# A change to a kernel

A Trainium2 kernel in Tile. Each change is traced through the code before it is run; then its result is given, and at the end why.

## The inputs

From the reference program:

~~~python
D_MODEL = 2048
BATCH = 1
SEQ = 512
DEPTH = 1
CHUNK = 64
N_META = 16
D_RWKV = 1024
RWKV_HEAD = 64
N_RWKV_HEADS = D_RWKV // RWKV_HEAD
D_DECAY_LORA = 64
D_AAA_LORA = 64
D_CONV = 1024
CONV_GROUP = 64
CONV_WIDTH = 3
RMS_EPS = 1e-6
LNX_EPS = 64e-5
RW_COLS = 4 * D_RWKV + D_DECAY_LORA + D_AAA_LORA
CV_COLS = 4 * D_CONV
IN_COLS = RW_COLS + CV_COLS
D_MIX = D_RWKV + D_CONV
kernel_name = "hymba_rwkv7_shortconv_block"
_drawn_inputs = setup_inputs
def setup_inputs(seed: int = 0) -> dict:
    key = jax.random.key(seed)
    ks = jax.random.split(key, 20)
    f32 = jnp.float32
    x = jax.random.normal(ks[0], (BATCH, SEQ, D_MODEL), f32)
    meta_tokens = jax.random.normal(ks[1], (N_META, D_MODEL), f32)
    norm_in_g = 1.0 + 0.05 * jax.random.normal(ks[2], (DEPTH, D_MODEL), f32)
    w_in = jax.random.normal(ks[3], (DEPTH, D_MODEL, IN_COLS), f32) * D_MODEL ** -0.5
    mu_shift = jax.random.uniform(ks[4], (DEPTH, RW_COLS), f32)
    w0 = jax.random.uniform(ks[5], (DEPTH, D_RWKV), f32, minval=-6.0, maxval=1.0)
    w_lora_up = jax.random.normal(ks[6], (DEPTH, D_DECAY_LORA, D_RWKV), f32) * D_DECAY_LORA ** -0.5
    a0 = 0.1 * jax.random.normal(ks[7], (DEPTH, D_RWKV), f32)
    a_lora_up = jax.random.normal(ks[8], (DEPTH, D_AAA_LORA, D_RWKV), f32) * D_AAA_LORA ** -0.5
    k_k = 0.85 + 0.05 * jax.random.normal(ks[9], (DEPTH, D_RWKV), f32)
    k_a = 1.0 + 0.05 * jax.random.normal(ks[10], (DEPTH, D_RWKV), f32)
    r_k = 0.1 * jax.random.normal(ks[11], (DEPTH, N_RWKV_HEADS, RWKV_HEAD), f32)
    lnx_g = 1.0 + 0.05 * jax.random.normal(ks[12], (DEPTH, D_RWKV), f32)
    lnx_b = 0.01 * jax.random.normal(ks[13], (DEPTH, D_RWKV), f32)
    conv_w = jax.random.normal(ks[14], (DEPTH, CONV_WIDTH, D_CONV), f32) * CONV_WIDTH ** -0.5
    w_out = jax.random.normal(ks[15], (DEPTH, D_MIX, D_MODEL), f32) * D_MIX ** -0.5
    norm_f_g = 1.0 + 0.05 * jax.random.normal(ks[16], (D_MODEL,), f32)
    return {"x": x, "meta_tokens": meta_tokens, "norm_in_g": norm_in_g, "w_in": w_in,
            "mu_shift": mu_shift, "w0": w0, "w_lora_up": w_lora_up, "a0": a0,
            "a_lora_up": a_lora_up, "k_k": k_k, "k_a": k_a, "r_k": r_k,
            "lnx_g": lnx_g, "lnx_b": lnx_b, "conv_w": conv_w, "w_out": w_out,
            "norm_f_g": norm_f_g}
def setup_inputs(seed=0):
    import zlib
    import numpy as np
    out = dict(_drawn_inputs(seed))
    spreads = {}
    factors = {'w_lora_up': 3.754,
     'a0': 5.063,
     'k_k': 12.272,
     'k_a': 3.761,
     'lnx_g': 3.981,
     'lnx_b': 28.445}
    for name, (base, spread) in spreads.items():
        noise = np.random.default_rng([zlib.crc32(name.encode()), seed]).standard_normal(out[name].shape)
        drawn = base * np.exp(spread * noise) if base else spread * noise
        out[name] = __import__('jax').numpy.asarray(drawn.astype(out[name].dtype))
    for name, factor in factors.items():
        out[name] = (out[name] * factor).astype(out[name].dtype)
    return out
~~~

## The kernel

This version passes the check below. Parts that the changes do not touch are left out, as marked.

~~~python
from contextlib import ExitStack, nullcontext
import numpy as np
import concourse.bass as bass
import concourse.tile as tile
from concourse import mybir
from concourse._compat import with_exitstack
F32 = mybir.dt.float32
F32R = mybir.dt.float32r
I32 = mybir.dt.int32
AF = mybir.ActivationFunctionType
ALU = mybir.AluOpType
AX = mybir.AxisListType
PSUM = bass.MemoryType.PSUM
DRAM = bass.MemoryType.DRAM
P = 128
# ... lines 16 to 20 left out
CH = 64
NCH = SEQ // CH + 1
LP = NCH * CH
NPAIR = 8
# ... lines 25 to 32 left out
OPW = 6 * CH
O_AR, O_KK, O_BR, O_X = 0, 128, 256, 320
SCR = NCH * 8 * BLK + 64
FW = dict(
    evac=34, start=1062, lora=2200, gram=8800, meta={0: 2000}, gram_b=13500, gram2=5500, misc=2000, v=2000, vt=1000, solve=24500, more={0: 5500, 2: 2400},
    tr=3200, lev=3000, cp=4200, out=1500, begin=19500, p=2900, u=2900, s=4200, mid=1000, last=3700, mix=2600,
# ... lines 39 to 63 left out
def shift_of(what, i, part):
# ... lines 65 to 70 left out
def hymba_kernel(ctx: ExitStack, tc: tile.TileContext, xt, xtok, front, w_in, w_out, pv, lup, cst, msk, gf, out):
# ... lines 72 to 83 left out
    opd = [dp.tile([NCH * P * OPW], F32, tag=f"opd{j}", name=f"opd{j}", bufs=1) for j in range(NPAIR)]
# ... lines 85 to 133 left out
    keep = ctx.enter_context(tc.tile_pool(name="keep", bufs=1, side="right"))
# ... lines 135 to 151 left out
    pi = ph1.enter_context(tc.tile_pool(name="pi", bufs=1, space=PSUM))
# ... lines 153 to 162 left out
    pwarm = pi.tile([P, 512], F32, tag="ser", name="pwarm")
# ... lines 164 to 179 left out
    def split_x(kt, cols=slice(0, L)):
        gain = ng[:, kt : kt + 1]
        nc.scalar.activation(xh[:, kt, cols], raw[kt][:, cols], AF.Copy, scale=gain)
# ... lines 183 to 195 left out
    def split_piece(n, a, t):
        hi, lo = quarters[2 * n]
        cols = slice(a, a + t.shape[1])
# ... lines 199 to 221 left out
    with tc.manual_schedule(engines={mybir.EngineType.DVE, mybir.EngineType.Activation}):
        split_piece(0, 0, fr[0][:, KT : KT + P])
        split_x(0, slice(0, 272))
        split_x(0, slice(272, L))
# ... lines 226 to 308 left out
    def steps(ps, ranges, k4, q, ks=range(4), rs_=range(2)):
        hi, lo = quarters[q]
        for r, (a, b) in enumerate(ranges):
            if r not in rs_:
                continue
            for k in ks:
                kt = 4 * k4 + k
                w = slice(k * P, (k + 1) * P)
# ... lines 317 to 321 left out
    def banks(ranges, name, pool, tag):
        return [pool.tile([P, b - a], F32, tag=tag, name=f"ps_{name}_{r}") for r, (a, b) in enumerate(ranges)]
    def next_banks():
        what, i = plan[state["tile"] + 1]
        return [pm.tile([P, 512], F32, tag="main", name=f"ps_{what}{i}_{r}") for r in range(2)]
# ... lines 327 to 341 left out
    def scaled(ranges, ps, dst, base):
        if len(ranges) == 2 and ps[0].shape[1] == SEQ // 2:
            n = ps[1].shape[1] - SEQ // 2
            e = (tp if n == 4 else cq).tile([P, n], F32, tag=f"ex{n}", name="ex", bufs=2)
            with ahead():
# ... lines 347 to 360 left out
    def shift_full(ps, m, name, dst):
# ... lines 362 to 365 left out
        nc.scalar.activation(sh, pr[:, 0:L], AF.Copy, scale=col(V_MU, m))
# ... lines 367 to 370 left out
    def shift_real(ps, m, name, dst):
# ... lines 372 to 374 left out
        nc.scalar.activation(sh, pr[:, 1 : SEQ + 1], AF.Copy, scale=col(V_MU, m))
# ... lines 376 to 380 left out
    def gate(g, name):
        th = tm(f"th_{name}")[:, 0:SEQ]
        nc.scalar.activation(th, g, AF.Tanh, scale=0.5)
# ... lines 384 to 397 left out
    def use(what, i, ps):
# ... lines 399 to 416 left out
        elif what == "h":
# ... lines 418 to 424 left out
            nc.scalar.activation(cv, u[:, 0:SEQ], AF.Copy, scale=col(V_CW, i))
# ... lines 426 to 452 left out
    def token_scale_sums():
        pss = pi.tile([P, 8], F32, tag="misc", name="pss")
# ... lines 455 to 464 left out
        nc.gpsimd.tensor_copy(yb, var[:, 1, 0:5].unsqueeze(2).to_broadcast([P, 5, P]))
        return yb
    def token_scale(yb, part):
        prs = pi.tile([P, 512], F32, tag="misc", name="prs")
        if part == 0:
# ... lines 470 to 477 left out
    def mains():
# ... lines 479 to 481 left out
        pd = [pi.tile([P, SEQ], F32, tag="ser", name="ps_B0")]
# ... lines 483 to 493 left out
        for k4 in range(1, 4):
            for n, (ps, rg) in enumerate(four):
# ... lines 496 to 498 left out
                if (k4, n) == (3, 3):
                    for ks, part in ((range(1), 0), (range(1, 3), 4), (range(3, 4), None)):
                        yield from steps(ps, rg, k4, 2 * h + k4 % 2, ks)
                        if part is not None:
                            token_scale(yb, part)
                        if part == 4:
# ... lines 505 to 541 left out
    def fill(ns):
        while ns > 0:
            seen = len(ready)
            t = step()
            if t is None:
                return
            ns -= t
            if len(ready) > seen:
                ns += FW["evac"]
# ... lines 551 to 553 left out
    def low_rank(i, j, up, w0, name, pad):
# ... lines 555 to 557 left out
        for a, b in ((0, 272), (272, L)):
            z = pz.tile([P, b - a], F32, tag="tz", name=f"{name}_{a}")
            nc.tensor.matmul(z, hi[:, j], la[:, j, a:b], start=True, stop=False)
            nc.tensor.matmul(z, lo[:, j], la[:, j, a:b], start=False, stop=True)
            with tc.high_priority(offset=AHEAD):
                if a == 0:
                    nc.scalar.activation(t[:, 0:META], z[:, 0:META], AF.Tanh, bias=w0, scale=0.5)
                    nc.scalar.activation(t[:, CH : 5 * CH], z[:, META:272], AF.Tanh, bias=w0, scale=0.5)
                else:
                    nc.scalar.activation(t[:, 5 * CH : LP], z, AF.Tanh, bias=w0, scale=0.5)
            fill(FW["lora"])
        return t
    def ahead():
        return tc.high_priority(offset=AHEAD)
# ... lines 572 to 587 left out
    heads = [(h, slice(64 * h, 64 * h + 64), slice(64 - 64 * h, 128 - 64 * h)) for h in range(2)]
    place = [(i % 2) * 4 + i // 2 for i in range(NPAIR)]
    dd = keep.tile([P, NCH, NPAIR], F32, name="dd")
    def spot(i, row, rows_n, c0, cn, step, o, n):
        d = opd[i]
        return bass.AP(
            tensor=d.tensor, offset=d.offset + (c0 * P + row) * OPW + o, ap=[[OPW, rows_n], [step * P * OPW, cn], [1, n]]
        )
    def stash(i, src, o, n, row=0, rows_n=P, c0=0, cn=NCH, step=1):
# ... lines 597 to 604 left out
    def prepare(i):
# ... lines 606 to 612 left out
        fill(FW["start"] if i else 6700)
# ... lines 614 to 619 left out
        nc.scalar.activation(e1[:, :, 1 : CH + 1], c3(cc), AF.Exp, scale=ALPHA)
        e2 = tr(f"e2{i}")
        nc.scalar.activation(e2, cc, AF.Exp, scale=-ALPHA)
# ... lines 623 to 636 left out
        nc.gpsimd.tensor_copy(dd[:, :, place[i]], e1[:, :, CH])
# ... lines 638 to 647 left out
        nc.scalar.activation(sq, k, AF.Square, scale=col(V_KK, i))
        rh, rl = split(r, f"rk{i}", SEQ)
        fill(FW["gram_b" if p else "gram"] + FW["meta"].get(i, 0))
# ... lines 651 to 658 left out
        def gram(z, c, c0):
            for h, hs, ho in heads:
                nc.tensor.matmul(
                    z[h][:, c - c0],
                    bk[hs, c, h : h + 2, :].rearrange("p a s -> p (a s)"),
                    ar[hs, c].rearrange("p a s -> p (a s)"),
                    start=True, stop=True,
                )
        def gram_meta():
            z = early or next_banks()
            norms = key_norms(z[0][:, 96 : 96 + NS]) if late else None
            for h, hs, ho in heads:
                nc.tensor.matmul(
                    z[h][:, 0:META],
                    bk[hs, 0, h : h + 2, :].rearrange("p a s -> p (a s)"),
                    ar[hs, 0, 0, 0:META],
# ... lines 675 to 679 left out
            with ahead():
# ... lines 681 to 684 left out
            with ahead():
# ... lines 686 to 696 left out
        def masked(z, c0, c1):
            with ahead():
                for h in range(2):
                    nc.vector.tensor_tensor(
                        out=gt[:, h, c0:c1],
                        in0=z[h],
                        in1=gmask[:, h].unsqueeze(1).to_broadcast([P, c1 - c0, P]),
# ... lines 704 to 710 left out
        zc = [pi.tile([P, 4, P], F32, tag=("misc", "ser")[h], name=f"g{i}_5_{h}") for h in range(2)]
# ... lines 712 to 717 left out
        fill(FW["gram2"] - FW["meta"].get(i, 0))
        zb = pi.tile([P, SEQ], F32, tag="ser", name=f"zb{i}")
# ... lines 720 to 722 left out
        fill(FW["misc"])
# ... lines 724 to 739 left out
        stash_later(1500, i, ar.rearrange("p c a s -> p c (a s)"), O_AR, 2 * CH)
        for h, hs, ho in heads:
            stash_later(5500 + 1000 * h, i, gt[ho, h], O_KK, 2 * CH, 64 * h, 64)
            stash_later(7500 + 1000 * h, i, gt[hs, h, :, CH:P], O_BR, CH, 64 * h, 64)
# ... lines 744 to 794 left out
        for h, hs, ho in heads:
# ... lines 796 to 809 left out
        fill(FW["v"])
# ... lines 811 to 822 left out
        fill(FW["vt"])
        return dict(gt=gt, xT=xT, xo=xo, i=i)
    def invert(two):
        first = two[0]["i"]
        both = range(2)
        fill(FW["solve"] + FW["more"].get(first, 0))
        run_pending(float("inf"))
        xn = [tr(f"xn{t['i']}") for t in two]
        with ahead():
# ... lines 832 to 837 left out
        ts_ = [tr(f"ts{first}_{e}")[:, 0 : 8 * CH].rearrange("p (n s) -> p n s", s=CH) for e in range(2)]
        for t in ts_:
            nc.gpsimd.memset(t, 0.0)
        fill(FW["tr"])
        z = [pz.tile([P, 8, 2, 16], F32, tag="tz", name=f"t{first}_{e}") for e in range(2)]
        for q in both:
            for k in range(4):
                for e, c in ((0, 2 * k + 2), (1, 2 * k + 1)):
                    for h, hs, ho in heads:
                        nc.tensor.matmul(
                            z[e][ho if e else hs, 4 * q + k], two[q]["gt"][hs, h, c, 0:CH],
                            blocks16(xn[q][hs, c * CH : (c + 1) * CH], 0), start=True, stop=True,
                        )
        with ahead():
            for e in range(2):
                nc.scalar.copy(ts_[e].rearrange("p n (b s) -> p n b s", s=16)[:, :, 0:4:2], z[e])
        fill(FW["lev"])
        z = [pz.tile([P, 8, 2, 16], F32, tag="tz", name=f"z{first}_{e}") for e in range(2)]
        for q in both:
            xT, xo = two[q]["xT"], two[q]["xo"]
            for k in range(4):
                for h, hs, ho in heads:
                    nc.tensor.matmul(
                        z[0][hs, 4 * q + k], ts_[0][hs, 4 * q + k], blocks16(xT[hs, 2 * k + 2], 1), start=True, stop=True
                    )
                for h, hs, ho in heads:
                    nc.tensor.matmul(
                        z[1][hs, 4 * q + k], ts_[1][ho, 4 * q + k], blocks16(xo[ho, k], 1), start=True, stop=True
                    )
        quads = [(h, slice(64 * h, 64 * h + 32), slice(64 * h + 32, 64 * h + 64)) for h in range(2)]
        other = [slice(96, 128), slice(32, 64)]
        xm = [cq.tile([P, NCH - 1, 32], F32, tag=f"xm{q}", name=f"xm{two[q]['i']}") for q in both]
        with ahead():
            for q in both:
                xT, xo = two[q]["xT"], two[q]["xo"]
                for e in range(2):
                    nc.vector.copy_predicated(
                        xT[:, 2 - e : NCH : 2].rearrange("p c (b s) -> p c b s", s=16)[:, :, 1:4:2],
                        blocks16(ms, 1).unsqueeze(1).to_broadcast([P, 4, 2, 16]), z[e][:, 4 * q : 4 * q + 4],
                    )
                nc.vector.transpose(xm[q], xT[:, 1:NCH, 0:32])
            for q in both:
                xT, xo = two[q]["xT"], two[q]["xo"]
                for h, lo, hi in quads:
                    nc.vector.tensor_copy(xo[other[h], :, 32:CH], xT[hi, 1 : NCH - 1 : 2, 32:CH])
        fill(FW["cp"])
        fill(FW["tr"])
        def level_a(z):
            for q in both:
                for k in range(4):
                    for e, c in ((0, 2 * k + 2), (1, 2 * k + 1)):
                        for h, lo, hi in quads:
                            nc.tensor.matmul(
                                z[e][other[h] if e else hi, q, k], two[q]["gt"][lo, h, c, 32:CH],
                                xm[q][lo, c - 1], start=True, stop=True,
                            )
            return lambda: take_a(z)
        def take_a(z):
            tm_[:] = [cq.tile([P, 2, 4, 32], F32, tag=f"tm{e}", name=f"tm{first}_{e}") for e in both]
            with ahead():
                for e in both:
                    for h, lo, hi in quads:
                        nc.scalar.copy(tm_[e][hi], z[e][hi])
        def level_b(z):
            for q in both:
                xT, xo = two[q]["xT"], two[q]["xo"]
                for k in range(4):
                    for h, lo, hi in quads:
                        nc.tensor.matmul(
                            z[0][lo, q, k], tm_[0][hi, q, k], xT[hi, 2 * k + 2, 32:CH], start=True, stop=True
                        )
                    for h, lo, hi in quads:
                        nc.tensor.matmul(
                            z[1][lo, q, k], tm_[1][other[h], q, k], xo[other[h], k, 32:CH], start=True, stop=True
                        )
            return lambda: take_b(z)
        def take_b(z):
            with ahead():
                for q in both:
                    for e in both:
                        for h, lo, hi in quads:
                            nc.vector.tensor_copy(two[q]["xT"][lo, 2 - e : NCH : 2, 32:CH], z[e][lo, q])
            later(5500, put_inverse)
        def put_inverse():
            for t in two:
                if t["i"] % 2 == 0:
                    stash(t["i"], t["xT"], O_X, CH)
                else:
                    for h, hs, ho in heads:
                        stash(t["i"], t["xT"][hs], O_X, CH, 64 - 64 * h, 64)
        tm_ = []
        if first < NPAIR - 2:
            state["levels"] = [level_a, level_b]
            fill(2 * FW["lev"] - 3000 + FW["out"])
            return
        for level in (level_a, level_b):
            level([pz.tile([P, 2, 4, 32], F32, tag="tz", name=f"{level.__name__}{first}_{e}") for e in both])()
# ... lines 935 to 947 stand in the diff
            if c < NCH - 1:
                nc.sync.dma_start(
                    uv[ho, h], vd[(2 * c + h) * n : (2 * c + h + 1) * n].rearrange("(s j d) -> s j d", j=NPAIR, d=CH)
                )
                nc.sync.dma_start(
                    bw[hs].rearrange("p j h d -> p (j h d)"),
                    bass.AP(
                        tensor=bd.tensor, offset=bd.offset + (h * (NCH - 1) + c) * CH * NPAIR * P,
                        ap=[[NPAIR * P, CH], [1, NPAIR * P]],
                    ),
                )
        ops[c] = vn, uv, bw
    def recur(ch):
        ops = {}
# ... lines 962 to 968 stand in the diff
            z = [pz.tile([P, 2, 4, CH], F32, tag="tz", name=f"rz{c}_{e}") for e in range(2)]
            for k in range(4):
                for part in range(0 if c else 1, 2):
                    for e in range(2):
                        t = ops[c, 2 * k + e]
                        o = O_KK if part else O_AR
                        for h, hs, ho in heads:
                            nc.tensor.matmul(
                                z[e][ho if e else hs, 0, k], t[hs, o : o + CH],
                                vn[hs, 4 * e + k] if part else st[hs, 4 * e + k],
                                start=(part == 0 or c == 0), stop=(part == 1),
                            )
            pn = ch.tile([P, 2, 4, CH], F32, tag="pn", name=f"pn{c}", bufs=2)
# ... lines 982 to 990 stand in the diff
                    for h, hs, ho in heads:
                        m = ho if e else hs
                        nc.tensor.matmul(z[e][hs, 1, k], t[m, O_X : O_X + CH], pn[m, e, k], start=True, stop=True)
            with ahead():
# ... lines 995 to 1034 stand in the diff
        yt = ch.tile([P, NPAIR * CH], F32, tag="yt", name=f"yt{c}", bufs=2)
        def spread(j):
            return nv[:, j].unsqueeze(2).to_broadcast([P, NPAIR, CH])
        for z, j in zip(zs, (slice(0, 4), slice(4, NPAIR))):
            nc.vector.tensor_reduce(out=nv[:, 0, j], in_=z, op=ALU.add, axis=AX.X)
            nc.vector.scalar_tensor_tensor(
                out=yc[:, j], in0=spread(0)[:, j], scalar=-1.0 / CH, in1=z, op0=ALU.mult, op1=ALU.add
            )
        yq = yt.rearrange("p (j s) -> p j s", s=CH)
        nc.scalar.activation(yq, yc, AF.Square)
        nc.vector.tensor_reduce(out=nv[:, 1], in_=yq, op=ALU.add, axis=AX.X)
        nc.gpsimd.tensor_scalar(
            out=nv[:, 2], in0=nv[:, 1], scalar1=1.0 / CH, scalar2=LNX_EPS, op0=ALU.mult, op1=ALU.add
        )
        rsqrt(nv[:, 3], nv[:, 2])
        nc.vector.tensor_tensor(out=yc, in0=yc, in1=spread(3), op=ALU.mult)
        nc.vector.transpose(yt, yc.rearrange("p j s -> p (j s)"))
        def put():
            for b in range(4):
                nc.sync.dma_start(
                    bass.AP(
                        tensor=yd.tensor,
                        offset=yd.offset + (b // 2) * NPAIR * CH * SEQ + (c - 1) * CH + 32 * (b % 2),
                        ap=[[SEQ, 32], [32 * SEQ, 2 * NPAIR], [1, 32]],
                    ),
                    yt[32 * b : 32 * b + 32].rearrange("p (t s) -> p t s", s=32),
                )
        later(10500, put)
    for i in range(0, NPAIR, 2):
        invert([prepare(i), prepare(i + 1)])
    until("g", NPAIR - 1)
    run_pending(float("inf"))
    ph2.close()
    with tc.tile_pool(name="ch", bufs=1, side="right", reuse_waits="tile") as ch:
        recur(ch)
    pp = ctx.enter_context(tc.tile_pool(name="pp", bufs=1, side="right", reuse_waits="tile"))
    mix = [pp.tile([P, 4, SEQ], F32, tag=f"R{m}", name=f"mix{m}") for m in range(4)]
    for j in range(NPAIR + 4, KT):
        if ("gc", j - NPAIR) not in ready:
            direct[j] = mix[j // 4][:, j % 4]
    pt = ExitStack()
    gp = pt.enter_context(tc.tile_pool(name="gp", bufs=1, side="right", reuse_waits="tile"))
    parts = {}
    HT = SEQ // 2
    T0, T1 = slice(0, HT), slice(HT, SEQ)
    def split_mix(j):
        n = HT if j < NPAIR else SEQ
        parts[j] = [pp.tile([P, n], F32R, name=f"m{a}{j}") for a in range(2)]
        mh, ml = parts[j]
        raw = mix[j // 4][:, j % 4]
        if j < NPAIR:
            rb = gp.tile([P, SEQ], F32, tag="rb", name=f"rb{j}", bufs=3)
            gg = gp.tile([P, SEQ], F32, tag="gg", name=f"gg{j}", bufs=3)
            nc.sync.dma_start(rb, rbd[j])
            nc.sync.dma_start(gg, gated[j])
            for h, hs, ho in heads:
                o = ((1 - h if place[j] >= 4 else h) * NPAIR + place[j]) * CH
                nc.sync.dma_start(raw[hs], yd[o : o + CH])
            for x, w, z, o in ((raw, 0, rb, ALU.mult), (raw, 1, gg, ALU.add)):
                nc.vector.scalar_tensor_tensor(
                    out=raw, in0=x, scalar=hl[:, w, j : j + 1], in1=z, op0=o, op1=(ALU.add, ALU.mult)[w]
                )
        elif j not in direct:
            nc.sync.dma_start(raw, mixd[j])
        nc.scalar.copy(mh, raw[:, 0:n])
        nc.vector.tensor_tensor(out=ml, in0=raw[:, 0:n], in1=mh.bitcast(F32), op=ALU.subtract)
    forms = {"S3": (0, T1), "S5": (0, T0), "S1": (2, T1), "S4": (2, T0)}
    def quarter(k, tk, q):
        return mix[2 * k + q][:, :, tk]
    def sums(q):
        a11, a21, a12, a22 = quarter(0, T0, q), quarter(0, T1, q), quarter(1, T0, q), quarter(1, T1, q)
        nc.vector.tensor_tensor(out=a22, in0=a22, in1=a21, op=ALU.subtract)
        nc.vector.tensor_tensor(out=a21, in0=a11, in1=a21, op=ALU.subtract)
        nc.vector.scalar_tensor_tensor(out=a11, in0=a22, scalar=-1.0, in1=a11, op0=ALU.mult, op1=ALU.subtract)
        nc.vector.scalar_tensor_tensor(out=a12, in0=a11, scalar=-1.0, in1=a12, op0=ALU.mult, op1=ALU.subtract)
    for j in range(NPAIR, NPAIR + 4):
        split_mix(j)
        fill(FW["last"])
    run_pending(float("inf"))
    for j in range(NPAIR):
        split_mix(j)
        fill(FW["mix"])
# ... lines 1117 to 1127 left out
    for _ in flow:
# ... lines 1129 to 1155 left out
    def left(prod, jj, part, s):
        w = LEFT[prod]
        tk = slice(s * P, (s + 1) * P)
        if isinstance(w, str):
            return sform[w, jj // 4][part][:, jj % 4, tk]
        if w == 0:
            return parts[jj][part][:, tk]
        return parts[NPAIR + jj][part][:, w][:, tk]
# ... lines 1164 to 1181 left out
    def split_unit(unit, t, home=None):
        for q in range(2):
            rq = t()[:, q * 512 : (q + 1) * 512]
            if home is None:
                hi, lo = parts_of(("out", 0, 0), f"o{U[unit]}_{q}")
# ... lines 1187 to 1189 left out
            last = nc.vector.tensor_tensor(out=lo, in0=rq, in1=hi.bitcast(F32), op=ALU.subtract)
            right[unit, q] = (hi, lo)
        if unit[:2] == (1, "M3"):
            last_low[unit[2]] = last.ins
        if unit[:2] == (0, "M7"):
            last_low[unit[1:]] = last.ins
# ... lines 1196 to 1200 left out
    def squares(t, n, part=None):
        o = slice(0, 512) if part is None else slice(256 * part, 256 * part + 256)
        sq = pw.tile([P, 512], F32, tag="sqj", name=f"sqj{n}_{t}_{part}")
        j = (0, 1, 3, 2)[n] + (part or 0)
        nc.scalar.activation(sq[:, o], here(t, n)[:, o], AF.Square, scale=DM**-0.5, accum_out=ssq[:, t, j : j + 1])
    def gain(t, n, eng, o=slice(0, 512)):
# ... lines 1207 to 1261 left out
    def gain(t, n, eng, o=slice(0, 512)):
# ... lines 1263 to 1266 left out
        tiles = [
            pw.tile([P, 4, HT], F32R, tag=f"{f}0{a}", name=f"home{g}{a}").rearrange("p a b -> p (a b)") for a in range(2)
        ]
# ... lines 1270 to 1328 left out
    for u, unit in enumerate(units):
        half, prod, g = unit
        if half and prod == "M2":
            break
# ... lines 1333 to 1354 left out
    def finish(t, ns):
        r = scales[t]
        o = out[t * P : (t + 1) * P]
        for n in ns:
# ... lines 1359 to 1361 left out
            else:
                x, a, b = xa[t], 0, 1024
                nc.scalar.activation(x, x, AF.Copy, scale=r)
            nc.sync.dma_start(o[:, a:b], x)
    def finish_last(t):
        r = scales[t]
        o = out[t * P : (t + 1) * P]
        L0, R0 = slice(0, 256), slice(256, 512)
        def scale(n, part, on_act=False):
            x = here(t, n)[:, part]
            if (n, part) == (2, R0):
                cols = slice(1024 + part.start, 1024 + part.stop)
                nc.vector.scalar_tensor_tensor(out=x, in0=x, scalar=r, in1=gfb[:, cols], op0=ALU.mult, op1=ALU.mult)
            elif on_act:
                nc.scalar.activation(x, x, AF.Copy, scale=r)
            else:
                nc.vector.tensor_scalar(out=x, in0=x, scalar1=r, scalar2=1.0, op0=ALU.mult, op1=ALU.mult)
        def send(n, part, eng):
            eng.dma_start(o[:, 512 * n + part.start : 512 * n + part.stop], here(t, n)[:, part])
        whole = slice(0, 512)
        scale(3, whole)
        scale(0, whole, True)
        scale(2, L0)
        scale(2, R0)
        scale(1, L0, True)
        scale(1, R0)
# ... lines 1388 to 1391 left out
    with tc.manual_schedule(engines={mybir.EngineType.DVE, mybir.EngineType.Activation, mybir.EngineType.Pool}):
# ... lines 1393 to 1407 left out
        ends = [po.tile([P, 256], F32, tag="o", name=f"end{part}") for part in range(2)]
        for part in range(2):
            cols = slice(256 * part, 256 * part + 256)
            for jj in range(8):
                hi, lo = right[(1, "M2", jj // 2), jj % 2]
                for n, (m, w) in enumerate(((0, hi), (1, hi), (0, lo))):
                    nc.tensor.matmul(
                        ends[part], left("M2", jj, m, 1), w[:, cols], start=(jj == 0 and n == 0), stop=(jj == 7 and n == 2)
                    )
            h = here(1, 2)[:, cols]
            nc.vector.tensor_tensor(out=h, in0=h, in1=ends[part], op=ALU.add)
            if part:
                sq = pw.tile([P, 512], F32, tag="sqj", name="sq_end")
                nc.vector.tensor_tensor_reduce(
                    out=sq[:, 0:256], in0=h, in1=h, scale=1.0 / DM, scalar=fv[:, 1, 0:1],
# ... lines 1423 to 1426 left out
            else:
                squares(1, 2, part)
                gain(1, 2, nc.vector, cols)
            if part == 0:
# ... lines 1431 to 1433 left out
def _layout(i):
# ... lines 1435 to 1439 left out
    w, xv, xo = np.array(w), slice(16, 32), slice(0, NPAIR)
# ... lines 1441 to 1446 left out
    def swapped(a, first, last):
        a = np.array(cols(a))
        a[:, first:last] = np.roll(a[:, first:last], CH, 0)
# ... lines 1450 to 1485 left out
~~~

## The check

Each version is built for the chip and then run in the instruction-level simulator with its race detector on. The run must end, and the outputs must be finite and agree with the reference within bounds. A version can fail by a data race, a semaphore race, a deadlock, NaN or inf, wrong values, a read of memory that it has not written, or a refusal by the build. The simulator fills memory that was never written with NaN and refuses most reads of bytes that still belong to an earlier tile. Tile gives a tile its slot at its first write; tiles of one tag take their slots in the order in which the code first writes them, while other ready work may be reordered; a deadlock over slots is found when the kernel is built. The race detector takes semaphore waits and drains, with what follows from them, as order. Queue order serves between TensorE's matmuls and transposes, except in the row-tile case below; on another engine it does not order a compute instruction's write after an earlier compute instruction's read, whatever the distance. It also counts as data races, when nothing orders them, two engines on one PSUM bank and 32-partition quadrant, reads included; two matmuls from different row tiles of one tiling mode into one bank and quadrant; and two Pool instructions in which different Q7 cores both read or both write the same 16 partitions, the cores being counted from each operand's start partition. A wait on an engine's compute instruction covers its earlier compute instructions. Most reads of SBUF or PSUM bytes last written under another tensor's name are refused, padding included.

## Change 1, to the kernel above

~~~diff
--- before.py
+++ after.py
@@ -935,13 +935,13 @@
             fill(FW["lev"] if level is level_a else FW["begin"])
     def load_chunk(ch, c, pairs, ops):
         for i in pairs:
-            t = ch.tile([P, OPW], F32, tag=f"ct{i}", name=f"ct{i}_{c}", bufs=2)
+            t = ch.tile([P, OPW], F32, tag=f"ct{i}", name=f"ct{i}_{c}", bufs=3 if i < 4 else 2)
             nc.sync.dma_start(t, spot(i, 0, P, c, 1, 1, 0, OPW))
             ops[c, i] = t
     def load_shared(ch, c, ops):
         n = CH * NPAIR * CH
-        vn = ch.tile([P, NPAIR, CH], F32, tag="vn", name=f"vn{c}", bufs=2)
-        uv = ch.tile([P, 2, NPAIR, CH], F32, tag="uv", name=f"uv{c}", bufs=2)
+        vn = ch.tile([P, NPAIR, CH], F32, tag="vn", name=f"vn{c}", bufs=3)
+        uv = ch.tile([P, 2, NPAIR, CH], F32, tag="uv", name=f"uv{c}", bufs=3)
         bw = ch.tile([P, NPAIR, 2, CH], F32, tag="bw", name=f"bw{c}", bufs=2)
         nc.sync.dma_start(vn, vd[2 * c * n : (2 * c + 2) * n].rearrange("(s j d) -> s j d", j=NPAIR, d=CH))
         for h, hs, ho in heads:
@@ -962,7 +962,21 @@
         for c in range(2):
             load_chunk(ch, c, range(NPAIR), ops)
             load_shared(ch, c, ops)
-        st = None
+        st, states = None, {}
+        def outputs(c, tag):
+            vn, uv, bw = ops[c]
+            zy = pi.tile([P, 2, 4, CH], F32, tag=tag, name=f"zy{c}")
+            for k in range(4):
+                for n in range(3):
+                    for e in range(2):
+                        t, j = ops[c, 2 * k + e], 4 * e + k
+                        for h, hs, ho in heads:
+                            o = (O_AR + CH, O_KK + CH, O_BR)[n]
+                            x = (states[c][hs, j], vn[hs, j], uv[hs, h, j])[n]
+                            nc.tensor.matmul(
+                                zy[hs if e else ho, e, k], t[hs, o : o + CH], x, start=(n == 0), stop=(n == 2)
+                            )
+            return zy[:, 0], zy[:, 1]
         for c in range(NCH):
             last = c == NCH - 1
             vn, uv, bw = ops[c]
@@ -982,9 +996,7 @@
             with ahead():
                 for e in range(2):
                     nc.scalar.activation(pn[:, e], z[e][:, 0], AF.Copy, scale=-1.0)
-            if c and not last:
-                load_chunk(ch, c + 1, range(4, NPAIR), ops)
-            fill(FW["p"])
+            zy = outputs(c - 1, "ser") if c > 1 else fill(FW["p"])
             for k in range(4):
                 for e in range(2):
                     t = ops[c, 2 * k + e]
@@ -995,40 +1007,33 @@
                 for h, hs, ho in heads:
                     nc.scalar.copy(uv[hs, h, 0:4], z[0][hs, 1])
                     nc.vector.tensor_copy(uv[hs, h, 4:8], z[1][hs, 1])
+            if c and not last:
+                load_chunk(ch, c + 1, range(4, NPAIR), ops)
+            if zy:
+                norm(ch, zy, c - 1)
             fill(FW["u"])
-            if not last:
-                zs = pi.tile([P, NPAIR, CH], F32, tag="misc", name=f"zs{c}")
-                for k in range(4):
-                    for e in range(2):
-                        j = 4 * e + k
-                        for h, hs, ho in heads:
-                            nc.tensor.matmul(zs[hs, j], bw[:, j, h], uv[:, h, j], start=True, stop=True)
-            if c:
-                zy = (pi.tile([P, 4, CH], F32, tag="ser", name=f"zy{c}"), z[0][:, 0])
-                for k in range(4):
-                    for n in range(3):
-                        for e in range(2):
-                            t, j = ops[c, 2 * k + e], 4 * e + k
-                            for h, hs, ho in heads:
-                                o = (O_AR + CH, O_KK + CH, O_BR)[n]
-                                x = (st[hs, j], vn[hs, j], uv[hs, h, j])[n]
-                                nc.tensor.matmul(
-                                    zy[e][hs if e else ho, k], t[hs, o : o + CH], x, start=(n == 0), stop=(n == 2)
-                                )
+            if last:
+                norm(ch, outputs(c, "misc"), c)
+                fill(FW["s"] + FW["mid"])
+                break
+            zs = pi.tile([P, NPAIR, CH], F32, tag="misc", name=f"zs{c}")
+            for k in range(4):
+                for e in range(2):
+                    j = 4 * e + k
+                    for h, hs, ho in heads:
+                        nc.tensor.matmul(zs[hs, j], bw[:, j, h], uv[:, h, j], start=True, stop=True)
             if c + 2 < NCH:
                 load_chunk(ch, c + 2, range(0, 4), ops)
                 load_shared(ch, c + 2, ops)
-            if not last:
-                new = ch.tile([P, NPAIR, CH], F32, tag="st", name=f"st{c}", bufs=2)
-                scale = dd[:, c].unsqueeze(2).to_broadcast([P, NPAIR, CH])
-                with ahead():
-                    if c:
-                        nc.vector.tensor_tensor(out=new, in0=zs, in1=st, op=ALU.add)
-                    nc.vector.tensor_tensor(out=new, in0=new if c else zs, in1=scale, op=ALU.mult)
-                st = new
-            if c:
-                norm(ch, zy, c)
-            fill(FW["s"] + FW["mid"])
+            new = ch.tile([P, NPAIR, CH], F32, tag="st", name=f"st{c}", bufs=2)
+            scale = dd[:, c].unsqueeze(2).to_broadcast([P, NPAIR, CH])
+            with ahead():
+                if c:
+                    nc.vector.tensor_tensor(out=new, in0=zs, in1=st, op=ALU.add)
+                nc.vector.tensor_tensor(out=new, in0=new if c else zs, in1=scale, op=ALU.mult)
+            st = new
+            states[c + 1] = st
+            fill(FW["s"] + FW["mid"] + (FW["p"] if c else 0))
     def norm(ch, zs, c):
         nv = ch.tile([P, 4, NPAIR], F32, tag="nv", name=f"nv{c}", bufs=2)
         yc = ch.tile([P, NPAIR, CH], F32, tag="yc", name=f"yc{c}", bufs=2)
~~~

### Trace

1. Hunks in diff order.
 - `load_chunk`: tags `ct0`..`ct3` go to 3 slots, and `ct4`..`ct7` stay at 2.
 - `load_shared`: `vn` and `uv` go to 3 slots, and `bw` stays at 2.
 - `recur` head: adds `states` and `outputs(c, tag)`. The latter fills one PSUM tile `zy` `[P, 2, 4, CH]` of pool `pi`, tag `ser` or `misc`, and returns its two halves.
 - After `pn`: `fill(FW["p"])` becomes `outputs(c - 1, "ser")` for c > 1. The load of pairs 4..7 moves below it.
 - After the `uv` copies: that load, then `norm(ch, zy, c - 1)`. The last chunk runs `outputs(c, "misc")`, `norm`, `fill` and `break`. The `zs` block loses its guard. The old output block, whose two halves lay in the `ser` tile and in `z[0][:, 0]`, is removed.
 - The state update loses its guard, stores `states[c + 1] = st`, and the last `fill` grows.

2. Chunk indices. `NCH = SEQ // CH + 1` is 9, so c runs 0..8. For c = 0 and 1, `zy` is the value of `fill`, whose printed exit is a bare `return`, so `if zy:` is false. For c = 2..8, `norm` gets chunks 1..7, and the `last` branch gives 8. The old `if c:` gave 1..8, so the set is unchanged.

3. States. `states[c + 1] = st` at the end of trip c stores `st{c}`, and `outputs(c)` reads `states[c]`, which is `st{c-1}`, the state entering chunk c. The old block read `st` before reassigning it, so this is the same tensor. Is it overwritten early with two `st` slots? Trip 2: `outputs(1)` reads `st0`; `new` of that trip, `st2`, takes that slot later in the code, so its release covers the read. Trip 8 reads `st6` for chunk 7 and `st7` for chunk 8, and writes no new state. The slots suffice.

4. `ct` slots. Pairs 0..3: trip c loads c+2 after `outputs(c - 1)`. In trip 2, chunk 4 takes chunk 1's slot while 2 and 3 stay, which makes three. Pairs 4..7: in trip 2, chunk 3 takes chunk 1's slot, again after `outputs(1)`. In trip 1, chunk 2 takes chunk 0's, which was last used in trip 0. In trip 7, chunk 8 takes chunk 6's after `outputs(6)`. No first write waits for a reader that comes later in the code.

5. `vn`, `uv`, `bw`. In trip 2, `load_shared(ch, 4, ops)` replaces chunk 1's `vn` and `uv`, whose last reads are in `outputs(1)` of the same trip. `bw` chunk 2 is read by `zs` just before chunk 4 replaces it. For chunk 8, `uv[ho, h]` and `bw` have no DMA, yet `outputs(8)` reads only `uv[hs, h, j]`, written by the two copies, and `break` skips `zs`. So nothing unwritten is read.

6. SBUF growth: four `ct` slots of 384 × 4 = 1536 bytes, one `vn` slot of 2048 and one `uv` slot of 4096, together 12,288 bytes per partition. The sizes of the other pools are left out, so the total cannot be formed.

7. The shape of the new tile. `zy` holds 2 × 4 × 64 × 4 = 2048 bytes per partition, exactly one PSUM bank. Both values of `e` therefore write the same bank. The old code kept them apart: `zy[0]` was the `ser` tile and `zy[1]` was `z[0][:, 0]`, two tiles in two banks.

8. Row tiles within that bank. Each product has stationary `t[hs, o : o + CH]` and moving operand on `hs`, so it contracts 64 rows starting at 0 (h = 0) or 64 (h = 1). The destination is `zy[hs if e else ho, e, k]`. For k = 0, n = 0, in issue order:
 - e=0, h=0: rows 0-63, output partitions 64-127.
 - e=0, h=1: rows 64-127, output partitions 0-63.
 - e=1, h=0: rows 0-63, output partitions 0-63.
 - e=1, h=1: rows 64-127, output partitions 64-127.
 
 The second and third write quadrants 0 and 1 of one bank from different row tiles, both of 64 rows by 64 columns, so of one tiling mode. The first and fourth do so in quadrants 2 and 3. Question: does anything order them?

9. Between those calls there is no engine other than TensorE, no wait and no drain. Their columns are disjoint (`e` picks a different 256-column half), so no data dependence exists either. The Trainium skill's page on PSUM (Partial Sum Buffer) says that two TensorE writes from different row tiles of one mode into one bank and quadrant raise the collision, disjoint partitions being the safe case only for column tiles; software must synchronise them. Tile leaves two TensorE instructions to queue order, which does not serve across row tiles. So the conflict stands in every `outputs` call, first at c = 2.

10. Was the same mixture already present elsewhere in the recurrence? In `z[e][ho if e else hs, 0, k]` bank `z[1]` pairs rows `hs` with outputs `ho`. The later `z[e][hs, 1, k]` with `t[m]`, `m = ho` for e = 1, pairs rows `ho` with outputs `hs`, the same row-to-output pairing. `z[0]` uses rows `hs` for outputs `hs` throughout, and the old `zy[1]` in that bank did too. `zs` contracts all 128 rows. In each of these banks a quadrant gets one row tile, so the shared `zy` bank is a new condition.

11. Accumulation bits in the same bank. The order is n outer, e inner, with `start=(n == 0)`. After e=0, h=1 starts its group in partitions 0-63, e=1, h=0 starts another in the same bank and quadrants. The same page states that such a start clears the bits of the whole bank in the quadrants written. At n = 1 the e=0 product then finds its bit clear and overwrites the state term instead of adding to it. Half the heads lose the `st` part of their output, so even in strict queue order the values are wrong. The old banks kept only one group open at a time in each quadrant.

12. Remaining places. `norm` reads `zy[:, 0]` and `zy[:, 1]` on VectorE after the products, a cross-engine read that Tile orders. For the last trip, the `misc` tile follows `zs7`, whose readers are the state update of trip 7, so no slot cycle shows. `ser` is reused only after `norm` of the previous chunk has read it, also earlier in code. All new operands are SBUF into TensorE and PSUM into VectorE, which is legal.

13. Weighing. Two faults follow from packing both `e` halves into one bank: the unordered row-tile writes, and the cleared accumulation bits. Both hold on every schedule. The detector meets the first at the second and third products of `outputs(1)` in trip 2. The forecast is a data race, a PSUM bank conflict between row tiles, with wrong values behind it.

Verdict before the run: it fails with a data race (chance of passing: 3 in 100).

### Result

The version failed with a data race.

~~~text
PsumBankConflict: PSUM bank conflict (core 0): PE WRITE(zy1_8809) and the earlier PE WRITE(zy1_8809) both use PSUM bank 6, partitions 0-31, and nothing orders them: the earlier instruction is PE instruction #5516 and engine PE is only synchronized with PE instructions through #5445. PSUM collision: two Tensor Engine matmuls from different row tiles (stationary operands at SBUF partitions 64 and 0, tiling mode 64x64) write the same PSUM bank quadrant (partitions 0-63 and 0-63) without ordering. The PE array runs different row tiles of one tiling mode concurrently; on trn2 this is NRT error 1004 (PSUM_COLLISION) at 4 or more fp32 columns per matmul and silently wrong sums at 1-2 columns.
Prior Instruction I-8811 :  PE Matmult out=[dt.float32@zy1_8809_set:[[512, 64], [1, 64]]] in=[dt.float32@st0_8515_set+32768:[[512, 64], [1, 64]], dt.float32@ct0_1_8355_set+24640:[[384, 64], [1, 64]]] start_tensor_calc=True stop_tensor_calc=False tile_size=(64, 64) tile_position=(64, 0) 
Current Instruction I-8812 :  PE Matmult out=[dt.float32@zy1_8809_set+256:[[512, 64], [1, 64]]] in=[dt.float32@st0_8515_set+256:[[512, 64], [1, 64]], dt.float32@ct1_1_8357_set+64:[[384, 64], [1, 64]]] start_tensor_calc=True stop_tensor_calc=False tile_size=(64, 64) tile_position=(0, 0) 
~~~

## Trying a fix

Steps 8 and 9 found this: I-8811 is e=0, h=1 at tile_position (64, 0), and I-8812 is e=1, h=0 at (0, 0), both writing zy1 in bank 6. Separate banks also cure step 11; z[0][:, 0], free after `pn`, already has the e=1 row pairing.

~~~diff
--- before.py
+++ after.py
@@ -964,10 +964,10 @@
             load_shared(ch, c, ops)
         st, states = None, {}
-        def outputs(c, tag):
+        def outputs(c, tag, spare):
             vn, uv, bw = ops[c]
-            zy = pi.tile([P, 2, 4, CH], F32, tag=tag, name=f"zy{c}")
-            for k in range(4):
-                for n in range(3):
-                    for e in range(2):
+            zy = (pi.tile([P, 4, CH], F32, tag=tag, name=f"zy{c}"), spare)
+            for e in range(2):
+                for k in range(4):
+                    for n in range(3):
                         t, j = ops[c, 2 * k + e], 4 * e + k
                         for h, hs, ho in heads:
@@ -975,7 +975,7 @@
                             x = (states[c][hs, j], vn[hs, j], uv[hs, h, j])[n]
                             nc.tensor.matmul(
-                                zy[hs if e else ho, e, k], t[hs, o : o + CH], x, start=(n == 0), stop=(n == 2)
+                                zy[e][hs if e else ho, k], t[hs, o : o + CH], x, start=(n == 0), stop=(n == 2)
                             )
-            return zy[:, 0], zy[:, 1]
+            return zy
         for c in range(NCH):
             last = c == NCH - 1
@@ -997,5 +997,5 @@
                 for e in range(2):
                     nc.scalar.activation(pn[:, e], z[e][:, 0], AF.Copy, scale=-1.0)
-            zy = outputs(c - 1, "ser") if c > 1 else fill(FW["p"])
+            zy = outputs(c - 1, "ser", z[0][:, 0]) if c > 1 else fill(FW["p"])
             for k in range(4):
                 for e in range(2):
@@ -1014,5 +1014,5 @@
             fill(FW["u"])
             if last:
-                norm(ch, outputs(c, "misc"), c)
+                norm(ch, outputs(c, "misc", z[0][:, 0]), c)
                 fill(FW["s"] + FW["mid"])
                 break
~~~

Each bank quadrant now gets one row tile and one open group. The e=0 products come first, so only the e=1 half waits for `pn`. No PSUM slot is added, and `norm` reads z[0] before its slot turns over. The remaining risk is `yt8` taking `yt6`'s slot: 2900 + 8100 + 2900 = 13900 of fill lies between their norms, against the put's 10500, so passing is likely. Chance of passing: 84 in 100.

The patched version passed the check.

The run confirms that the two-tile layout passes; it was not run on a chip. It tests the tile split and the new `e` order together, so neither is proven alone.

The patch cures the fault and keeps the deferred outputs. It gives up some overlap: the e=1 products wait for `pn`'s read of `z[0]`, and in the last trip also for `norm` of chunk 7. Comparing 13900 with 10500 guesses how the left-out `later` counts.

## Why change 1 failed

The deciding rule is in the Trainium skill's page on PSUM: different row tiles of one tiling mode may not write one bank and quadrant unordered. Before the change, `zy[0]` in the `ser` tile and `zy[1]` in `z[0][:, 0]` kept the two pairings in two banks.

The fault is not one of the simulator alone: the page reports error 1004, measured at 4 or more fp32 columns per matmul, and these matmuls write 64.

The trace in hindsight. Steps 8 and 9 decided it, and step 13 named the pair of products at which the run stopped.

Step 11's second fault, the cleared bits, follows from the same skill page, but the run stopped before showing it. The patched version lacks it, because each `e` has its own bank.

The pass also bears out that the slot counts of steps 3 to 5 suffice, since the patch leaves them as the change set them, and shows that the SBUF total, which step 6 could not form, fits.

To carry over. When a change merges two PSUM tiles into one bank, list for each quadrant the stationary operand's start partition of every matmul that writes it, and the accumulation groups open there at once. Disjoint columns alone make safe neither unordered writes from two row tiles of one tiling mode nor a second `start=True` while another group in that bank and quadrant is still open.
